# A change to a kernel

A Trainium2 kernel in Tile for eight cores. Each change is traced through the code before it is run; then its result is given, and at the end why.

## The inputs

From the reference program:

~~~python
D_MODEL = 1024
BATCH = 1
SEQ = 2048
DEPTH = 1
CHUNK = 64
Q_BLOCK = 128
HEAD_DIM = 64
D_MIX = D_MODEL
A_HEADS = 8
A_WIDTH = A_HEADS * HEAD_DIM
A_KV_DIM = HEAD_DIM
IDX_HEADS = 4
IDX_DIM = 64
TOPK_MAX = 256
B_HEADS = 8
B_KV_HEADS = 2
B_GROUP = B_HEADS // B_KV_HEADS
B_WIDTH = B_HEADS * HEAD_DIM
WINDOW = 128
WIN_CHUNKS = WINDOW // CHUNK
N_ALIBI = A_HEADS + B_HEADS
ALPHA = (2 * DEPTH) ** 0.25
BETA = (8 * DEPTH) ** -0.25
LN_EPS = 1e-5
SPLITS = (A_WIDTH, A_KV_DIM, A_KV_DIM, A_WIDTH, IDX_HEADS * IDX_DIM, IDX_DIM, IDX_HEADS,
          B_WIDTH, B_KV_HEADS * HEAD_DIM, B_KV_HEADS * HEAD_DIM, B_WIDTH)
IN_COLS = sum(SPLITS)
V_SLICES = (2, 9)
kernel_name = "hybrid_dsa_swa_sink_deepnorm"
_drawn_inputs = setup_float32
def setup_float32(seed: int = 0) -> dict:
    key = jax.random.key(0)
    k_x, k_in, k_out, k_sink, k_g, k_b = jax.random.split(key, 6)
    x = jax.random.normal(k_x, (BATCH, SEQ, D_MODEL), jnp.float32)
    col_scale = np.concatenate([np.full((s,), BETA if i in V_SLICES else 1.0, np.float32)
                                for i, s in enumerate(SPLITS)])
    w_in = (jax.random.normal(k_in, (DEPTH, D_MODEL, IN_COLS), jnp.float32)
            * (D_MODEL ** -0.5) * jnp.asarray(col_scale))
    w_out = jax.random.normal(k_out, (DEPTH, D_MIX, D_MODEL), jnp.float32) * (D_MIX ** -0.5) * BETA
    sinks = jax.random.normal(k_sink, (DEPTH, B_HEADS), jnp.float32) * 0.5
    ln_g = 1.0 + 0.02 * jax.random.normal(k_g, (DEPTH, D_MODEL), jnp.float32)
    ln_b = 0.02 * jax.random.normal(k_b, (DEPTH, D_MODEL), jnp.float32)
    return {"x": x, "w_in": w_in, "w_out": w_out, "sinks": sinks, "ln_g": ln_g, "ln_b": ln_b}
def setup_float32(seed=0):
    import zlib
    import numpy as np
    out = dict(_drawn_inputs(seed))
    spreads = {}
    factors = {}
    for name, (base, spread) in spreads.items():
        noise = np.random.default_rng([zlib.crc32(name.encode()), seed]).standard_normal(out[name].shape)
        drawn = base * np.exp(spread * noise) if base else spread * noise
        out[name] = __import__('jax').numpy.asarray(drawn.astype(out[name].dtype))
    for name, factor in factors.items():
        out[name] = (out[name] * factor).astype(out[name].dtype)
    return out
def setup_inputs():
    return {k: jnp.asarray(v).astype(jnp.bfloat16) for k, v in setup_float32(0).items()}
~~~

## The kernel

This version passes the check below. Parts that the changes do not touch are left out, as marked.

~~~python
import math
from statistics import NormalDist
import numpy as np
import ml_dtypes
import concourse.bass as bass
import concourse.tile as tile
from concourse import mybir
from concourse.kernels.custom_comms.mesh import tile_mesh_einops_device
from concourse.libnrt import PhysicalAddress, get_dma_mask_from_physical
from concourse.replica_groups import logical_to_physical_core_id
BF = mybir.dt.bfloat16
F32 = mybir.dt.float32
ACTF = mybir.ActivationFunctionType
ALU = mybir.AluOpType
AX = mybir.AxisListType
bf = ml_dtypes.bfloat16
# ... lines 17 to 22 left out
SLOPES = np.array([2.0 ** (-8.0 * (i + 1) / 16) for i in range(16)], dtype=np.float32)
SLA, SLB = SLOPES[0::2], SLOPES[1::2]
ALPHA = float(2 ** 0.25)
NEG = -1e18
HO = [0, 2, 4, 6, 1, 3, 5, 7]
# ... lines 28 to 34 left out
def host_consts():
    ident = np.eye(128, dtype=np.float32)
# ... lines 37 to 41 left out
    T, j = q // 128, q % 128
    chunk = 16 * T + 15 - j // 8
    t0 = 64 * chunk + j % 8
# ... lines 45 to 60 left out
    e2 = np.zeros((8, 128, 8, 2, 8), np.float32)
    sl = np.arange(128)
    for r in range(8):
        for cd in range(2):
            for i in range(8):
                t = 64 * (1 - cd) + 8 * r + i
                d = np.maximum(sl - t, 0)
                e2[r, :, :, cd, i] = np.exp(-2.0 * sla[None, :] * d[:, None])
    eb = np.zeros((8, 128, 2, 4, 8), np.float32)
    for r in range(8):
        for i in range(8):
            d = np.abs(64 + 8 * r + i - sl)
            for hh in range(8):
                eb[r, :, hh // 4, hh % 4, i] = np.exp(-SLB[hh] * d)
    vis = np.zeros((128, 16), np.float32)
    for p in range(128):
        vis[p] = np.where(np.arange(16) <= 15 - p // 8, 0.0, NEG)
    nd = NormalDist()
    tab = np.zeros((128, 9, 2), np.float32)
    for t in range(2):
        nk = 1024 * (t + 1)
        for p in range(128):
# ... lines 83 to 85 left out
            ah = 1.1 * math.sqrt(nk / (tg - 1.0) - 1.0)
            al = 1.1 * math.sqrt(max(nk / (n - tg) - 1.0, 0.01))
            z = nd.inv_cdf(1 - kr / n) if kr < n else -3.0
            fh = min(n * (1 - nd.cdf(ah)) - tg, -1.0)
            fl = max(n * (1 - nd.cdf(-al)) - tg, 1.0)
            tab[p, :, t] = [z, ah, -al, tg, -tg, -1e17 if n <= 256 else 1e38, fh, fl, nk / 2 - tg]
    tie = np.zeros((18, 2048), np.float32)
    tie[0] = -((s + 1) // 128 * 128)
    tie[1] = -((s + 1) % 128)
    tsel = np.zeros((18, 128), np.float32)
    tsel[0:2] = EPSZ
    for c in range(16):
        tie[2 + c] = np.where(s // 64 > 16 + c, NEG, 0.0)
        tsel[2 + c, 8 * (15 - c):8 * (15 - c) + 8] = 1.0
# ... lines 100 to 109 stand in the diff
    x, w_in, w_out = ins["x"][0], ins["w_in"][0], ins["w_out"][0]
    out = outs[0][0]
    ov = out.rearrange("(t c r i) d -> t c i r d", t=2, c=16, r=8, i=8)
    oh = out.rearrange("(t c p) d -> t c p d", t=2, c=16)
    SYNC = mybir.DependencyInfo(mybir.DependencyClass.Sync, mybir.DependencyReason.DATA)
    with (
        tc.sbuf_pool(name="pers", bufs=1) as P,
        tc.sbuf_pool(name="work", bufs=2) as W,
        tc.sbuf_pool(name="work1", bufs=1) as W1,
        tc.psum_pool(name="psa", bufs=2) as PSA,
        tc.psum_pool(name="psl", bufs=2) as PSL,
        tc.psum_pool(name="pso", bufs=1) as PSO,
        nc.allow_low_precision("bf16"),
    ):
        def psa():
            return PSA.tile([128, 512], F32, name="ps")
        def psl():
            return PSL.tile([128, 2, 512], F32, name="pl")
        def psbf():
            t = PSA.tile([128, 512], F32, name="ps")
# ... lines 130 to 139 left out
        ident = P.tile([128, 128], BF, name="ident")
        perm = P.tile([128, 128], BF, name="perm")
        nc.sync.dma_start(out=ident[:], in_=C["ident"][:, :])
        pid = nc.sync.partition_id()
        nc.sync.dma_start(out=xk, in_=x[bass.ds(pid * 256, 256), :].rearrange("(a p) d -> p a d", p=128))
        w_qi, _ = loadw("w_qi", 1152, 324)
        w_kv, _ = loadw("w_kv", 512, 128, 4096)
        nc.sync.dma_start(out=perm[:], in_=C["perm"][:, :])
        xq = P.tile([128, 2, 1024], BF, name="xq")
        xv = x.rearrange("(t c r i) d -> t r c i d", t=2, c=16, r=8, i=8)
        for t in range(2):
            nc.sync.dma_start(out=xq[:, t, :], in_=xv[t, bass.ds(pid, 1), :, :, :])
        w_kb, _ = loadw("w_kb", 1988, 256, 5120)
        e2 = P.tile([128, 8, 16], BF, name="e2")
        eb = P.tile([128, 64], BF, name="eb")
        qa = P.tile([128, 8, 256], BF, name="qa")
        R1 = P.tile([128, 8, 2, 256], BF, name="R1")
        nc.sync.dma_start(out=R1[64:72, :, 1, :], in_=C["alk"].rearrange("a (r c) -> a r c", r=8))
        nc.sync.dma_start(out=qa[64:72, :, :], in_=C["alq"][bass.ds(pid, 1), :, :].rearrange("o a (h q) -> (o a) h q", h=8))
# ... lines 159 to 161 left out
        bulk = []
        def loadbig(c0):
            u, o = WOFF[c0]
            v = big[u][:, o:o + 4096].rearrange("p (k c) -> p k c", k=8)
            bulk.append(nc.sync.dma_start(out=v, in_=wv[:, :, c0:c0 + 512]))
            return v
        w_qa = loadbig(0)
        first_bulk = bulk.pop()
        w_gb = loadbig(2244)
        w_ga = loadbig(640)
        w_qb = loadbig(1476)
        bulk.append(nc.sync.dma_start(out=e2[:], in_=C["e2"][bass.ds(pid, 1), :, :].rearrange("o p (h c) -> (o p) h c", h=8)))
# ... lines 174 to 179 stand in the diff
        lg = P.tile([128, 1024], BF, name="lg")
        lb = P.tile([128, 1024], BF, name="lb")
        bulk.append(nc.sync.dma_start(out=lg[:], in_=ins["ln_g"][0:1, :].broadcast_to([128, 1024])))
        bulk.append(nc.sync.dma_start(out=lb[:], in_=ins["ln_b"][0:1, :].broadcast_to([128, 1024])))
        vis = P.tile([128, 16], F32, name="vis")
        nc.gpsimd.dma_start(out=vis[:], in_=C["vis"][:, :])
        tab = P.tile([128, 9, 2], F32, name="tab")
        nc.gpsimd.dma_start(out=tab[:], in_=C["tab"].rearrange("p (c t) -> p c t", t=2))
        sm = P.tile([128, 11], F32, name="sm")
        nc.gpsimd.dma_start(out=sm[:], in_=C["sm"][:, :])
        tsel = P.tile([128, 128], BF, name="tsel")
        nc.vector.memset(tsel[:], 0.0)
        nc.gpsimd.dma_start(out=tsel[0:18, :], in_=C["tsel"][:, :])
        tie = P.tile([128, 2048], BF, name="tie")
        nc.vector.memset(tie[:], 0.0)
        nc.gpsimd.dma_start(out=tie[0:18, :], in_=C["tie"][:, :])
# ... lines 196 to 201 stand in the diff
        fuel = P.tile([128, 512], BF, name="fuel")
        nc.vector.memset(fuel[:], 0.0)
        def keep_warm(n, ps):
            for _ in range(n):
                nc.tensor.matmul(ps, lhsT=fuel[:, 0:128], rhs=fuel[:], start=True, stop=True)
        keep_warm(10, psa()[:])
        xkT = early[:, 2048:4096].rearrange("p (k c) -> p k c", k=8)
        xqT = P.tile([128, 8, 256], BF, name="xqT")
        def xpose(src, dst, idn):
# ... lines 211 to 219 left out
        def projT(ps, lhs, rhs):
            for k in range(8):
                nc.tensor.matmul(ps, lhsT=lhs(k), rhs=rhs[:, k, :], start=(k == 0), stop=(k == 7))
        xpose(xk, xkT, ident)
        S1 = P.tile([64, 2, 256], BF, name="S1")
        nc.gpsimd.memset(R1[64:128, :, 0, :], 0.0)
        ps = psa()
        projT(ps[0:64, 0:256], lambda k: w_qi[:, k, 256:320], xkT)
        projT(ps[0:64, 256:512], lambda k: w_kv[:, k, 0:64], xkT)
        s1 = nc.vector.tensor_copy(S1[:].rearrange("p a c -> p (a c)"), ps[0:64, :])
        S2 = P.tile([128, 648], BF, name="S2")
        R2 = P.tile([128, 8, 648], BF, name="R2")
        with tc.collective(replica_groups=GROUP, shared_outs=[R1[0:64]], sems=1) as cg:
            n1 = cg.remote_dma_broadcast_einops(R1[0:64].rearrange("p r a c -> p r (a c)"), S1[:].rearrange("p a c -> p (a c)"),
                                                remote_sem=cg.sems[0], repeat="R p f -> S p R f")
            xpose(xq, xqT, perm)
            ps = psa()
            projT(ps[:, 0:256], lambda k: w_kb[:, k, 0:128], xkT)
            nc.scalar.copy(S2[:, 0:256], ps[:, 0:256])
# ... lines 239 to 242 left out
            for t in (1, 0):
                ps = psa()
# ... lines 245 to 248 left out
                for h in range(4):
                    eng = nc.vector if t == 1 else nc.gpsimd
                    dgi = eng.tensor_scalar(dg[:, t, h, :], ident[:], wi[:, t, h:h + 1], None, ALU.mult)
                    if t == 1 and h == 0:
                        tc.add_manual_dep(first_bulk.ins, dgi.ins.name, SYNC, reason="behind the first exchange")
# ... lines 254 to 257 left out
            for m in range(2):
                ps = psa()
# ... lines 260 to 262 left out
            cg.wait_inc(cg.sems[0], n1, acquire=[R1[0:64]])
        def values_proj():
            for a in range(2):
                ps = psa()
# ... lines 267 to 277 left out
        def exchange2():
            with tc.collective(replica_groups=GROUP, shared_outs=[R2[:]], sems=1) as cg:
                n2 = cg.remote_dma_broadcast_einops(R2[:], S2[:], remote_sem=cg.sems[0], repeat="R p f -> S p R f")
                cg.wait_inc(cg.sems[0], n2, acquire=[R2[:]])
        def va_blk(b):
            o = 256 + 196 * (b % 2)
            return R2[:, b // 2, o:o + 65]
# ... lines 285 to 287 left out
        NK = [1024, 2048]
        Sc = [P.tile([128, NK[t]], F32, name="Sc%d" % t) for t in range(2)]
# ... lines 290 to 304 left out
        def score_sum(t, sc, R):
            ps = psa()
# ... lines 307 to 320 left out
        def evict_qa(po, u, v, eng):
            eng(qa[0:64, 4 * u + 2 * v:4 * u + 2 * v + 2, :], po[64 * u:64 * u + 64, v].rearrange("p (b q) -> p b q", b=2), 0.125)
        qb = P.tile([128, 32, 2, 4, 8], BF, name="qb")
        nc.gpsimd.memset(qb[0:64, :, 1], 0.0)
        nc.gpsimd.memset(qb[64:128, :, 0], 0.0)
        def wide():
            return PSO.tile([128, 2, 512], F32, name="O")
        def proj_qb():
            po = wide()
            proj_heads(po, w_qb)
            return po
        def proj_heads(po, w):
            for m in range(4):
                projT(po[:, m // 2, 256 * (m % 2):256 * (m % 2) + 256], lambda k: w[:, k, 128 * m:128 * m + 128], xqA)
        def evict_qb(po, kv, u, eng):
            eng(qb[64 * kv:64 * kv + 64, :, kv, u::2, :].rearrange("p c m i -> p m c i"),
                po[64 * u:64 * u + 64, kv, :].rearrange("p (m c i) -> p m c i", m=2, i=8), 0.125)
        gA = P.tile([128, 2, 512], BF, name="gA")
        gB = P.tile([128, 4, 256], BF, name="gB")
        silus = []
        def proj_ga():
            po = wide()
            for t in range(2):
                for k in range(8):
                    nc.tensor.matmul(po[:, t, :], lhsT=xqT[:, k, 128 * t:128 * t + 128], rhs=w_ga[:, k, :],
                                     start=(k == 0), stop=(k == 7))
            return po
        def silu(dst, po):
            silus.append(nc.scalar.activation(dst[:].rearrange("p a b -> p (a b)"), po[:].rearrange("p a b -> p (a b)"), ACTF.Silu))
        def cs(n):
            return n
        Pb = P.tile([128, 32, 64], BF, name="Pb")
        ones = P.tile([128, 64], BF, name="ones")
        nc.gpsimd.memset(ones[:], 1.0)
        vbS = P.tile([128, 16, 128], BF, name="vbS")
        def shift_vb():
            for a in range(2):
                o = 256 + 196 * a + 65
                nc.gpsimd.dma_start(out=vbS[64:128].rearrange("p (r a) d -> p a r d", a=2)[:, a],
                                    in_=R2[0:64, :, o:o + 128])
            nc.gpsimd.memset(vbS[0:64, 0, :], 0.0)
            nc.gpsimd.dma_start(out=vbS[0:64].rearrange("p (r a) d -> p a r d", a=2)[:, 1],
                                in_=R2[64:128, :, 256 + 65:256 + 65 + 128])
# ... lines 364 to 370 stand in the diff
                n = 8 * g + u
                c = cs(n)
                if c == 0:
                    nc.tensor.matmul(ps[:, 64 * u:64 * u + 64], lhsT=R2[:, 0, 0:128], rhs=qb[:, n],
                                     start=True, stop=True)
                    continue
                s0 = 64 * (c - 1)
                r0, o0 = s0 // 256, s0 % 256
                if o0 + 128 <= 256:
                    nc.tensor.matmul(ps[:, 64 * u:64 * u + 64], lhsT=R2[:, r0, o0:o0 + 128], rhs=qb[:, n],
                                     start=True, stop=True)
                else:
                    nc.tensor.matmul(ps[0:64, 64 * u:64 * u + 64], lhsT=R2[:, r0, 192:256], rhs=qb[:, n],
                                     start=True, stop=True)
                    nc.tensor.matmul(ps[64:128, 64 * u:64 * u + 64], lhsT=R2[:, r0 + 1, 0:64], rhs=qb[:, n],
                                     start=True, stop=True)
            return ps
        def window_exp(g, ps):
            pe_ = W.tile([128, 8, 64], BF, name="pe_")
            nc.scalar.activation(pe_[:].rearrange("p a b -> p (a b)"), ps[:], ACTF.Exp)
            nc.gpsimd.tensor_tensor(Pb[:, 8 * g:8 * g + 8, :], pe_[:], eb[:].unsqueeze(1).broadcast_to([128, 8, 64]),
                                    ALU.mult)
        def window_first():
            ps0 = wide()[:, 0, :]
            nc.tensor.matmul(ps0[64:128, 0:64], lhsT=R2[:, 0, 0:64], rhs=qb[:, 0], start=True, stop=True)
            return ps0
        def window_first_exp(ps0):
            nc.gpsimd.memset(Pb[0:64, 0, :], 0.0)
            pe0 = W1.tile([128, 64], BF, name="pe0")
            nc.scalar.activation(pe0[64:128, :], ps0[64:128, 0:64], ACTF.Exp)
            nc.gpsimd.tensor_tensor(Pb[64:128, 0, :], pe0[64:128, :], eb[64:128, :], ALU.mult)
        def window_sums(g, po, pl):
            for u in range(16):
                n = 16 * g + u
                c = cs(n)
                for kv in range(2):
                    if c % 2 == 1:
                        vv = vb_blk((c - 1) // 2, kv)
                    else:
                        vv = vbS[:, c // 2, 64 * kv:64 * kv + 64]
                    for w in range(2):
                        nc.tensor.matmul(po[64 * w:64 * w + 64, 32 * u + 16 * kv:32 * u + 16 * kv + 16], lhsT=vv,
                                         rhs=Pb[:, n, 32 * kv:32 * kv + 32].rearrange("p (m w i) -> p w m i", w=2, i=8)[:, w],
                                         start=True, stop=True, skip_group_check=True)
            for w in range(2):
                nc.tensor.matmul(pl[64 * w:64 * w + 64, :], lhsT=ones[:],
                                 rhs=Pb[:, 16 * g:16 * g + 16, :].rearrange("p n (m w i) -> p w n m i", w=2, i=8)[:, w],
                                 start=True, stop=True, skip_group_check=True)
# ... lines 419 to 427 stand in the diff
            nc.scalar.activation(rc[:], rc[:], ACTF.Exp, scale=-1.0)
        def window_out(g, w):
            tmp = W1.tile([128, 512], F32, name="tmp")
            nc.vector.scalar_tensor_tensor(tmp[:], w[0], 1.0 / ALPHA, w[3][:], ALU.mult, ALU.mult)
            nc.gpsimd.tensor_tensor(yB[:, 16 * g:16 * g + 16],
                                    tmp[:].rearrange("p (c j i) -> p c j i", j=4, i=8),
                                    gB[:, :, 128 * g:128 * g + 128].rearrange("p j (c i) -> p c j i", i=8), ALU.mult)
        PB = [P.tile([128, 7168], BF, name="early"), P.tile([128, 4096], BF, name="big0"),
              P.tile([128, 4096], BF, name="big1"), P.tile([128, 8192], BF, name="big2")]
# ... lines 437 to 445 left out
        def Pv(t, b):
            u, o = off[t, b]
            return PB[u][:, o:o + 8 * NQ[t][b]].rearrange("p (h q) -> p h q", h=8)
        def attn_logits(t, b, masked):
            nq = NQ[t][b]
            ps2 = psl()
            for g in range(2):
                lv = ps2[:, g, 0:4 * nq].rearrange("p (h q) -> p h q", h=4)
                nc.tensor.matmul(lv, lhsT=R1[0:72, b // 2, 1, 128 * (b % 2):128 * (b % 2) + 128],
                                 rhs=qa[0:72, 4 * g:4 * g + 4, 128 * t:128 * t + nq], start=True, stop=not masked)
                if masked:
                    nc.tensor.matmul(lv, lhsT=sel[t][:, 128 * b:128 * b + 128], rhs=hide[:, :, 0:nq], start=False, stop=True)
            return ps2
        def attn_exp(t, b, ps2):
            nq = NQ[t][b]
            nc.scalar.activation(Pv(t, b).rearrange("p (g h) q -> p g (h q)", g=2), ps2[:, :, 0:4 * nq], ACTF.Exp)
            if b >= 8 * t:
                nc.gpsimd.tensor_tensor(Pv(t, b)[:, :, nq - 16:nq], Pv(t, b)[:, :, nq - 16:nq], e2[:], ALU.mult)
        I32 = mybir.dt.int32
# ... lines 465 to 471 left out
        V = nc.vector
        TT = V.tensor_tensor
        def st(name, shape, dt=F32):
            return P.tile([128] + shape, dt, name=name)[:]
        LH = st("LH", [2, 2, 2])
        X = [st("X%d" % u, [2, 2]) for u in range(2)]
        E = st("E", [2, 2])
# ... lines 479 to 525 left out
        def search_init(lin, HP, LN):
# ... lines 527 to 538 left out
            TT(c2, LH[:, 1, 0, :], LH[:, 0, 0, :], ALU.subtract)
            V.tensor_scalar(c2, c2, 0.05, None, ALU.mult)
            TT(c1, LH[:, 0, 0, :], c2, ALU.add)
            TT(c2, LH[:, 1, 0, :], c2, ALU.subtract)
            TT(c1, c1, lin[:, 0, :], ALU.max)
            TT(X[0][:, 0, :], c1, c2, ALU.min)
        def remember(it):
            x_ = X[it % 2]
            TT(e_, x_[:, 1, :], x_[:, 1, :], ALU.mult)
            V.tensor_scalar(m3, e_, 16.0, None, ALU.is_le)
            V.copy_predicated(E, m3.unsqueeze(1).broadcast_to([128, 2, 2]), x_)
        def search_pass(it, bg):
            x_, xn = X[it % 2], X[(it + 1) % 2]
            f = x_[:, 1, :]
            count(x_)
            if it > 0:
                xp = X[(it - 1) % 2]
                TT(e_, xp[:, 1, :], xp[:, 1, :], ALU.mult)
                bg()
                V.tensor_scalar(m3, e_, 16.0, None, ALU.is_le)
                V.tensor_scalar(LH[:, :, 1, :], LH[:, :, 1, :], GAM, None, ALU.mult)
                V.copy_predicated(E, m3.unsqueeze(1).broadcast_to([128, 2, 2]), xp)
            TT(f[:, 0:1], cA, tab[:, 4, 0:1], ALU.add)
            V.scalar_tensor_tensor(f[:, 1:2], cS, -0.5, tab[:, 8, 1:2], ALU.mult, ALU.add)
            if it < NP - 1:
                V.tensor_scalar(m2[:, 0, :], f, 0.0, None, ALU.is_gt)
                V.tensor_scalar(m2[:, 1, :], f, 0.0, None, ALU.is_le)
                V.copy_predicated(LH, m2.unsqueeze(2).broadcast_to([128, 2, 2, 2]),
                                  x_.unsqueeze(1).broadcast_to([128, 2, 2, 2]))
                interpolate(xn[:, 0, :])
            else:
                remember(it)
        sel = [P.tile([128, NK[t]], BF, name="sel%d" % t) for t in range(2)]
        NM = 7
        mT = P.tile([128, NM, 128], BF, name="mT")
        Wt = [P.tile([128, NK[t]], F32, name="Wt%d" % t) for t in range(2)]
        cat = P.tile([128, 2, 9], F32, name="cat")
        nE = st("nE", [2])
        c16 = P.tile([128, 16], F32, name="c16")
# ... lines 578 to 588 stand in the diff
                V.tensor_scalar(sel[t][:, sl], Sc[t][:, sl], T, None, ALU.is_lt)
        def mask_T():
            pt = psl()[:, 0, :].bitcast(BF).rearrange("p (k c) -> p k c", k=8)
            for b in range(NM):
                nc.tensor.transpose(pt[:, b, :], sel[1][:, 128 * b:128 * b + 128], ident[:])
            V.tensor_scalar(mT[:], pt[:, 0:NM, :], -1.0, 1.0, ALU.mult, ALU.add)
        def attn_mult(b):
            TT(Pv(1, b), Pv(1, b), mT[:, b, :].unsqueeze(1).broadcast_to([128, 8, 128]), ALU.mult)
        def attn_pv(t, O, b, start, stop):
            nq = NQ[t][b]
            for p_, h in enumerate(HO):
                nc.tensor.matmul(O[h // 4][0:nq, 65 * (h % 4):65 * (h % 4) + 65], lhsT=Pv(t, b)[:, p_, :],
# ... lines 601 to 619 stand in the diff
                nc.tensor.matmul(po[n2], lhsT=ident[:], rhs=xq[:, t, sl], start=True, stop=False)
                for k in range(4):
                    nc.tensor.matmul(po[n2], lhsT=yBT[t][:, k, :], rhs=wo[:, 4 + k, sl], start=False, stop=False)
        def out_transpose(ygs, pl):
            pts, yTs = [], []
            for g in range(2):
                pt = pl[:, g, :].bitcast(BF).rearrange("p (k c) -> p k c", k=8)
                for k in range(2):
                    nc.tensor.transpose(pt[:, k, :], ygs[g][:, 128 * k:128 * k + 128], perm[:])
                pts.append(pt)
            for g in range(2):
                yT = W1.tile([128, 2, 128], BF, name="yT%d" % g)
                nc.scalar.copy(yT[:], pts[g][:, 0:2, :])
                yTs.append(yT)
            return yTs
        def out_second(po, yTs):
            for g in range(2):
                for n2 in range(2):
                    for k in range(2):
                        nc.tensor.matmul(po[n2], lhsT=yTs[g][:, k, :], rhs=wo[:, 2 * g + k, 512 * n2:512 * n2 + 512],
                                         start=False, stop=(g == 1 and k == 1))
        def layer_norm(t, po):
            sd = W.tile([128, 2, 6], F32, name="sd")
            for n2 in range(2):
                V.bn_stats(sd[:, n2, :], po[n2])
            mv = W.tile([128, 2], F32, name="mv")
            V.bn_aggr(mv[:], sd[:])
            rs = W.tile([128, 1], F32, name="rs")
            after_table(nc.scalar.activation(rs[:], mv[:, 1:2], ACTF.Ln, bias=zc[:, 3:4]))
            nc.scalar.activation(rs[:], rs[:], ACTF.Exp, scale=-0.5)
            nm = W.tile([128, 1], F32, name="nm")
            V.scalar_tensor_tensor(nm[:], mv[:, 0:1], -1.0, rs[:], ALU.mult, ALU.mult)
            yn = [W1.tile([128, 512], BF, name="yn%d" % u) for u in range(2)]
            yo = [W.tile([128, 512], BF, name="yo%d" % u) for u in range(2)]
            for n2 in range(2):
                sl = slice(512 * n2, 512 * n2 + 512)
                nc.scalar.activation(yn[n2][:], po[n2], ACTF.Identity, bias=nm[:], scale=rs[:])
                TT(yn[n2][:], yn[n2][:], lg[:, sl], ALU.mult)
                TT(yo[n2][:], yn[n2][:], lb[:, sl], ALU.add)
            return yo
        def ship(t, yo, cc):
            evs = [every[t][u][:, :, :, :] for u in range(2)]
            for arm in tc.SwitchCoreId([mybir.EngineType.Pool, mybir.EngineType.SP], n=512):
# ... lines 663 to 674 left out
                else:
                    to = PhysicalAddress.from_phys(phys[0], node_id=arm.node_id_4)
                    for u in range(2):
                        cc.remote_dma(every[t][u][:, rank - 1, :, :], yo[u][:], remote_sem=cc.sems[2 * t + u], pid=to.pnc,
                                      routing_id=to.rid, dma_engine_mask=masks[rank])
        yBT = [P.tile([128, 4, 128], BF, name="yBT%d" % t) for t in range(2)]
# ... lines 681 to 686 left out
        def load_table():
            p = nc.scalar.preload_act_table_set("natural_log_exp_and_others")
            for i in silus:
                tc.add_manual_dep(p.ins, i.ins.name, NOSYNC, reason="tables")
            table.append(p)
        def after_table(i):
            tc.add_manual_dep(i.ins, table[0].ins.name, NOSYNC, reason="tables")
        with tc.manual_schedule(engines={ENG.PE, ENG.DVE, ENG.Activation}):
            order = [(1, 0), (1, 1), (0, 0), (0, 1), (1, 2), (1, 3)]
            Rs, L, S, WL = {}, {}, {}, {}
            for n, (t, sc) in enumerate(order):
                Rs[n], f = score_dots(t, sc)
                if n == 0:
                    for d in bulk:
                        tc.add_manual_dep(d.ins, f.ins.name, SYNC, reason="bulk loads behind the first exchange")
# ... lines 702 to 715 left out
            gb_ = psl()
            proj_heads(gb_, w_gb)
            S["q"] = psl()
            proj_heads(S["q"], w_qb)
            ga_ = proj_ga()
            search_init(*sst)
            def before(it):
                if it == 1:
                    S["qa"] = psl()
                    proj_qa(S["qa"])
# ... lines 726 to 729 left out
                elif it == 5:
                    L[0] = attn_logits(1, 0, False)
                    L[1] = attn_logits(1, 1, False)
            mul, mulv = nc.scalar.mul, V.tensor_scalar_mul
            def acts(it):
                if it == 0:
                    silu(gB, gb_)
                elif it == 1:
                    evict_qb(S["q"], 1, 0, mul)
                    evict_qb(S["q"], 1, 1, mul)
                    evict_qb(S["q"], 0, 0, mul)
                elif it == 2:
                    silu(gA, ga_)
                    load_table()
                elif it == 3:
                    window_exp(0, WL[0])
                    WL[2] = window_logits(2)
                    window_first_exp(WL["f"])
                    window_exp(1, WL[1])
                    WL[3] = window_logits(3)
                    evict_qa(S["qa"], 0, 0, mul)
# ... lines 751 to 757 stand in the diff
                elif it == 5:
                    attn_exp(1, 0, L[0])
                    L[2] = attn_logits(1, 2, False)
                    window_recip(S["w"])
                elif it == 6:
                    S["w1"] = window_sums(1, psa()[:], psa()[:])
                    attn_exp(1, 1, L[1])
                    L[3] = attn_logits(1, 3, False)
                    attn_exp(1, 2, L[2])
                    L[4] = attn_logits(1, 4, False)
                elif it == 7:
                    ww = wide()
                    S["po"] = [ww[:, 0, :], ww[:, 1, :]]
                    out_first(0, S["po"])
                    attn_exp(1, 3, L[3])
            def dves(it):
                if it == 2:
                    evict_qb(S["q"], 0, 1, mulv)
                elif it == 3:
                    evict_qa(S["qa"], 1, 0, mulv)
# ... lines 778 to 789 stand in the diff
                acts(it)
            V.tensor_scalar(nE, E[:, 0, :], -PEN, None, ALU.mult)
# ... lines 792 to 797 stand in the diff
                nc.gpsimd.tensor_tensor(Wt[1][:, sl], Sc[1][:, sl], Wt[1][:, sl], ALU.subtract)
            window_recip(S["w1"])
            V.max(cat[:, 0, 1:9], Wt[0][:])
            L[5] = attn_logits(1, 5, False)
            keep_warm(4, S["w1"][1])
            attn_exp(1, 4, L[4])
            L[6] = attn_logits(1, 6, False)
            attn_exp(1, 5, L[5])
            attn_exp(1, 6, L[6])
            extract_T(0)
            V.max(c16[:, 8:16], Wt[1][:, 1024:2048])
            window_out(1, S["w1"])
            wfin(1)
            V.max(c16[:, 0:8], Wt[1][:, 0:1024])
            V.max(cat[:, 1, 1:9], c16[:])
            extract_T(1)
            O = [psa()[:], psa()[:]]
            def masked(t, b):
                attn_exp(t, b, attn_logits(t, b, True))
            masked(0, 0)
            masked(0, 1)
            for b in range(2, 8):
                masked(0, b)
                attn_pv(0, O, b - 2, b == 2, False)
            mask_T()
# ... lines 823 to 828 stand in the diff
                for b in range(NM):
                    attn_mult(b)
                yT = out_transpose(yg, psl())
                masked(1, 9)
                masked(1, 10)
                out_second(S["po"], yT)
                O = [psa()[:], psa()[:]]
                seq = [0, 7, 1, 8, 2, 9, 3, 10, 4, 11, 5, 12, 6, 13, 14, 15]
                done = 0
                for b in range(11, 16):
                    masked(1, b)
# ... lines 840 to 845 stand in the diff
                out_first(1, po)
                for c in seq[done:]:
                    attn_pv(1, O, c, False, c == 15)
                tr = wide()
# ... lines 850 to 855 stand in the diff
~~~

## The check

Each version is built for the chip and then run in the instruction-level simulator with its race detector on. The run must end, and the outputs must be finite and agree with the reference within bounds. A version can fail by a data race, a semaphore race, a deadlock, NaN or inf, wrong values, a read of memory that it has not written, or a refusal by the build. The simulator fills memory that was never written with NaN and refuses most reads of bytes that still belong to an earlier tile. Tile gives a tile its slot at its first write; tiles of one tag take their slots in the order in which the code first writes them, while other ready work may be reordered; a deadlock over slots is found when the kernel is built.

## Change 1, to the kernel above

~~~diff
--- before.py
+++ after.py
@@ -100,10 +100,18 @@
     hide = np.zeros((128, 4, 128), np.float32)
     for q_ in range(128):
         hide[q_, :, q_] = -1e9
+    tq = np.zeros((8, 128, 2), np.float32)
+    ebl = np.zeros((8, 64, 128), np.float32)
+    for r in range(8):
+        tq[r, :, 0], tq[r, :, 1] = t0[0:128] + 8 * r, t0[128:256] + 8 * r
+        for hh in range(8):
+            for i in range(8):
+                ebl[r, 8 * hh + i] = -SLB[hh] * np.abs(64 + 8 * r + i - sl)
     sm = np.tile(np.array([1, -1, 0, 1, 2, 3, 4, 5, 6, 7, 8], np.float32)[None], (128, 1))
     return dict(ident=ident.astype(bf), perm=perm.astype(bf), alq=alq.reshape(8, 8, 2048).astype(bf), alk=alk.astype(bf),
                 e2=e2.reshape(8, 128, 128).astype(bf), eb=eb.reshape(8, 128, 64).astype(bf),
-                vis=vis, tab=tab.reshape(128, 18), tie=tie.astype(bf), tsel=tsel.astype(bf), hide=hide.reshape(128, 512).astype(bf), sm=sm)
+                vis=vis, tab=tab.reshape(128, 18), tie=tie.astype(bf), tsel=tsel.astype(bf), hide=hide.reshape(128, 512).astype(bf), sm=sm,
+                tq=tq, ebl=ebl, pos=s.astype(np.float32)[None])
 def kernel(tc, ins, outs):
     nc = tc.nc
     C = {k: nc.inline_tensor(v, name="cst_" + k) for k, v in host_consts().items()}
@@ -174,6 +182,10 @@
         bulk.append(nc.sync.dma_start(out=eb[:], in_=C["eb"][bass.ds(pid, 1), :, :].rearrange("o p c -> (o p) c")))
         hide = P.tile([128, 4, 128], BF, name="hide")
         bulk.append(nc.sync.dma_start(out=hide[:], in_=C["hide"].rearrange("p (a q) -> p a q", a=4)))
+        tq = P.tile([128, 2], F32, name="tq")
+        bulk.append(nc.sync.dma_start(out=tq[:], in_=C["tq"][bass.ds(pid, 1), :, :].rearrange("o p c -> (o p) c")))
+        ebl = P.tile([64, 128], F32, name="ebl")
+        bulk.append(nc.sync.dma_start(out=ebl[:], in_=C["ebl"][bass.ds(pid, 1), :, :].rearrange("o p c -> (o p) c")))
         wo = P.tile([128, 8, 1024], BF, name="wo")
         bulk.append(nc.sync.dma_start(out=wo[:, 0:4, :], in_=w_out[0:512, :].rearrange("(k p) c -> p k c", p=128)))
         bulk.append(nc.sync.dma_start(out=wo[:, 4:8, :], in_=w_out[512:1024, :].rearrange("(k p) c -> p k c", p=128)))
@@ -196,6 +208,18 @@
         sk = P.tile([128, 4], BF, name="sk")
         for u in range(2):
             nc.gpsimd.dma_start(out=sk[64 * u:64 * u + 64, :], in_=ins["sinks"][0:1, u::2].broadcast_to([64, 4]))
+        Z = P.tile([128, 2, 5], F32, name="Z")
+        skc = P.tile([128, 4], F32, name="skc")
+        skn = P.tile([128, 4], F32, name="skn")
+        onef = P.tile([128, 1], F32, name="onef")
+        nc.gpsimd.memset(onef[:], 1.0)
+        nc.gpsimd.tensor_scalar(skc[:], sk[:], -60.0, 40.0, ALU.max, ALU.min)
+        nc.gpsimd.tensor_tensor(skn[:], sk[:], skc[:], ALU.subtract)
+        nc.gpsimd.tensor_scalar(skn[:], skn[:], 0.0, -1.0, ALU.is_equal, ALU.mult)
+        for j in range(3):
+            nc.gpsimd.tensor_tensor(skn[:, 0:1], skn[:, 0:1], skn[:, j + 1:j + 2], ALU.add)
+        for t in range(2):
+            nc.gpsimd.tensor_scalar(Z[:, t, 4:5], skn[:, 0:1], 4.0, None, ALU.add)
         warm = P.tile([128, 1], F32, name="warm")
         nc.gpsimd.memset(warm[:], 0.0)
         nc.scalar.activation(warm[:], warm[:], ACTF.Silu)
@@ -364,7 +388,7 @@
             nc.gpsimd.dma_start(out=vbS[0:64].rearrange("p (r a) d -> p a r d", a=2)[:, 0, 1:8],
                                 in_=R2[64:128, 0:7, 452 + 65:452 + 65 + 128])
         yB = P.tile([128, 32, 4, 8], BF, name="yB")
-        es = P.tile([128, 4], F32, name="es")
+        es = P.tile([128, 4, 8], F32, name="es")
         def window_logits(g):
             ps = psa()
             for u in range(8):
@@ -419,9 +443,12 @@
             ls = W1.tile([128, 16, 4, 8], F32, name="ls")
             rc = W1.tile([128, 512], F32, name="rc")
             return po, pl, ls, rc
-        def window_ls(w):
-            nc.vector.tensor_tensor(w[2][:], w[1].rearrange("p (c j i) -> p c j i", j=4, i=8),
-                                    es[:].unsqueeze(1).unsqueeze(3).broadcast_to([128, 16, 4, 8]), ALU.add)
+        wsum = [P.tile([128, 1], F32, name="wsum%d" % t) for t in range(2)]
+        def window_ls(w, t):
+            nc.vector.scalar_tensor_tensor(w[2][:].rearrange("p c j i -> p c (j i)"), w[1].rearrange("p (c s) -> p c s", c=16), 0.0,
+                                           es[:].rearrange("p j i -> p (j i)").unsqueeze(1).broadcast_to([128, 16, 32]), ALU.add, ALU.add,
+                                           accum_out=wsum[t][:])
+            nc.gpsimd.tensor_scalar(Z[:, t, 3:4], wsum[t][:], 1e19, None, ALU.is_gt)
         def window_recip(w):
             rc = w[3]
             after_table(nc.scalar.activation(rc[:], w[2][:].rearrange("p c j i -> p (c j i)"), ACTF.Ln))
@@ -578,11 +605,18 @@
         def pen(h):
             sl = slice(1024 * h, 1024 * h + 1024)
             nc.scalar.activation(Wt[1][:, sl], Sc[1][:, sl], ACTF.Relu, bias=nE[:, 1:2], scale=PEN)
+        jj, sb = st("jj", [2]), st("sb", [2])
+        def search_check():
+            nc.gpsimd.tensor_scalar(jj, E[:, 1, :], -1.0, 4.25, ALU.mult, ALU.add)
+            nc.gpsimd.tensor_scalar(jj, jj, 12582912.0, -12582912.0, ALU.add, ALU.add)
+            nc.gpsimd.tensor_tensor(sb, E[:, 1, :], E[:, 1, :], ALU.mult)
+            nc.gpsimd.tensor_scalar(sb, sb, 16.0, None, ALU.is_gt)
+            nc.gpsimd.tensor_tensor(sb, sb, tab[:, 5, :], ALU.mult)
+            nc.gpsimd.tensor_scalar(Z[:, :, 2], sb, 0.0, 1.0, ALU.max, ALU.min)
         def extract_T(t):
             V.tensor_copy(cat[:, t, 0:1], E[:, 0, t:t + 1])
-            jj, T, o9 = st("jj%d" % t, [1]), st("T%d" % t, [1]), st("o9%d" % t, [9])
-            V.tensor_scalar(jj, E[:, 1, t:t + 1], -1.0, 4.0, ALU.mult, ALU.add)
-            V.scalar_tensor_tensor(o9, sm[:, 2:11], jj, cat[:, t, :], ALU.is_equal, ALU.mult, accum_out=T)
+            T, o9 = st("T%d" % t, [1]), st("o9%d" % t, [9])
+            V.scalar_tensor_tensor(o9, sm[:, 2:11], jj[:, t:t + 1], cat[:, t, :], ALU.is_equal, ALU.mult, accum_out=T)
             TT(T, T, tab[:, 5, t:t + 1], ALU.min)
             for u in range(t + 1):
                 sl = slice(1024 * u, 1024 * u + 1024)
@@ -601,19 +635,114 @@
                                  rhs=va_blk(b), start=(start and h % 4 == 0), stop=stop,
                                  skip_group_check=True)
         every = [[nc.dram_tensor("every%d%d" % (t, u), [16, 7, 8, 512], BF) for u in range(2)] for t in range(2)]
+        lc = [P.tile([128, 8], F32, name="lc%d" % t) for t in range(2)]
+        flag = [P.tile([1, 1], I32, name="flag%d" % t) for t in range(2)]
+        junk4 = P.tile([128, 4], F32, name="junk4")
         def normalise(t, O):
             ygs = []
+            rl = W.tile([128, 8], F32, name="rl")
+            Ovs = [O[g][:, 0:260].rearrange("p (h e) -> p h e", e=65) for g in range(2)]
             for g in range(2):
-                rl = W.tile([128, 4], F32, name="rl%d" % g)
+                V.tensor_scalar(lc[t][:, 4 * g:4 * g + 4], Ovs[g][:, :, 64], 1e-30, 1e30, ALU.max, ALU.min)
+            V.reciprocal(rl[:], lc[t][:])
+            for g in range(2):
                 ya = W1.tile([128, 4, 64], F32, name="ya%d" % g)
                 yg = W.tile([128, 256], BF, name="yg%d" % g)
-                Ov = O[g][:, 0:260].rearrange("p (h e) -> p h e", e=65)
-                V.reciprocal(rl[:], Ov[:, :, 64])
-                TT(ya[:], Ov[:, :, 0:64], rl[:].unsqueeze(2).broadcast_to([128, 4, 64]), ALU.mult)
+                TT(ya[:], Ovs[g][:, :, 0:64], rl[:, 4 * g:4 * g + 4].unsqueeze(2).broadcast_to([128, 4, 64]), ALU.mult)
                 V.scalar_tensor_tensor(yg[:], ya[:].rearrange("p h e -> p (h e)"), 1.0 / ALPHA,
                                        gA[:, t, 256 * g:256 * g + 256], ALU.mult, ALU.mult)
                 ygs.append(yg)
+            for g in range(2):
+                V.scalar_tensor_tensor(junk4[:], Ovs[g][:, :, 64], 0.0, lc[t][:, 4 * g:4 * g + 4], ALU.add, ALU.not_equal,
+                                       accum_out=Z[:, t, g:g + 1])
             return ygs
+        def raise_flag(t, O):
+            ps = O[0][0:1, 300:305]
+            nc.tensor.matmul(ps, lhsT=onef[:], rhs=Z[:, t, :], start=True, stop=True, skip_group_check=True)
+            V.reduce_max(flag[t][:], ps, axis=AX.X)
+            return nc.values_load(flag[t][0:1, 0:1])
+        def recompute(t, po, Op, S_):
+            nk, nb, fl = NK[t], NK[t] // 128, "p a b -> p (a b)"
+            V.tensor_copy(Wt[t][:], Sc[t][:])
+            for _ in range(32):
+                V.max(c16[:, 0:8], Wt[t][:])
+                V.match_replace(out=Wt[t][:], in_to_replace=c16[:, 0:8], in_values=Wt[t][:], imm_value=-3e38)
+            V.tensor_scalar(sel[t][:], Wt[t][:], -1e38, None, ALU.is_gt)
+            V.scalar_tensor_tensor(sel[t][:], Sc[t][:], -1e17, sel[t][:], ALU.is_lt, ALU.max)
+            skb, skf = W1.tile([64, 1], BF, name="skb"), W1.tile([64, 1], F32, name="skf")
+            for hh in range(8):
+                nc.sync.dma_start(out=skb[8 * hh:8 * hh + 8, :], in_=ins["sinks"][0:1, hh:hh + 1].broadcast_to([8, 1]))
+            V.tensor_copy(skf[:], skb[:])
+            Lw = Wt[1][0:64, 0:512].rearrange("p (c s) -> p c s", c=4)
+            Pw = PB[0][0:64, 0:512].rearrange("p (c s) -> p c s", c=4)
+            mw, lw, ew = (W1.tile([64, 4], F32, name=n) for n in ("mw", "lw", "ew"))
+            tr_ = S_[:, 1, :].bitcast(BF).rearrange("p (k c) -> p k c", c=64)
+            def b4(v):
+                return v[:].unsqueeze(2).broadcast_to([64, 4, 128])
+            for n0 in range(16 * t, 16 * t + 16, 4):
+                for u in range(4):
+                    n = n0 + u
+                    k0 = 64 * (n - 1)
+                    for hf in range(2):
+                        kk = max(k0 + 64 * hf, 0)
+                        nc.tensor.matmul(S_[0:64, 0, 128 * u + 64 * hf:128 * u + 64 * hf + 64],
+                                         lhsT=qb[:, n].rearrange("p a b c -> p (a b c)"),
+                                         rhs=R2[:, kk // 256, kk % 256:kk % 256 + 64], start=True, stop=True,
+                                         skip_group_check=True)
+                TT(Lw, S_[0:64, 0, :].rearrange("p (c s) -> p c s", c=4), ebl[:].unsqueeze(1).broadcast_to([64, 4, 128]), ALU.add)
+                if n0 == 0:
+                    V.memset(Lw[:, 0, 0:64], -1e30)
+                V.reduce_max(mw[:], Lw, axis=AX.X)
+                V.tensor_scalar(mw[:], mw[:], skf[:], None, ALU.max)
+                TT(Lw, Lw, b4(mw), ALU.subtract)
+                nc.scalar.activation(Lw, Lw, ACTF.Exp)
+                nc.scalar.activation(ew[:], mw[:], ACTF.Exp, bias=skf[:], scale=-1.0)
+                V.reduce_sum(lw[:], Lw, axis=AX.X)
+                TT(lw[:], lw[:], ew[:], ALU.add)
+                V.reciprocal(lw[:], lw[:])
+                TT(Pw, Lw, b4(lw), ALU.mult)
+                for u in range(4):
+                    nc.tensor.transpose(tr_[:, u, :], Pw[:, u, :], ident[0:64, 0:64])
+                V.tensor_copy(Pb[:, n0:n0 + 4, :], tr_[:, 0:4, :])
+            window_sums(t, S_[:, 0, :], S_[:, 1, :])
+            for j in range(4):
+                V.scalar_tensor_tensor(yBT[t][:, j, :].rearrange("p (c i) -> p c i", i=8),
+                                       S_[:, 0, :].rearrange("p (c j i) -> p c j i", j=4, i=8)[:, :, j, :], 1.0 / ALPHA,
+                                       gB[:, j, 128 * t:128 * t + 128].rearrange("p (c i) -> p c i", i=8), ALU.mult, ALU.mult)
+            out_first(t, po)
+            D = Wt[0][:] if t == 0 else Sc[1][:]
+            L = Wt[1][:, 0:nk]
+            nc.sync.dma_start(out=D, in_=C["pos"][0:1, 0:nk].broadcast_to([128, nk]))
+            V.tensor_scalar(D, D, tq[:, t:t + 1], None, ALU.subtract)
+            V.scalar_tensor_tensor(D, D, -1.0, D, ALU.mult, ALU.max)
+            Pn = PB[0][:, 0:nk]
+            PT = PB[0][:, 2048:2048 + nk].rearrange("p (b q) -> p b q", q=128)
+            ygs = [W.tile([128, 256], BF, name="yg%d" % g) for g in range(2)]
+            mx, l1 = W1.tile([128, 1], F32, name="mx"), W1.tile([128, 1], F32, name="l1")
+            for h in range(8):
+                for u in range(t + 1):
+                    sl = slice(1024 * u, 1024 * u + 1024)
+                    for v in range(2):
+                        nc.tensor.matmul(S_[:, v, :], lhsT=qa[0:64, HO.index(h), 128 * t:128 * t + 128],
+                                         rhs=R1[0:64, 4 * u + 2 * v:4 * u + 2 * v + 2, 1, :], start=True, stop=True)
+                    V.scalar_tensor_tensor(L[:, sl], D[:, sl], -float(SLA[h]), S_[:].rearrange(fl), ALU.mult, ALU.add)
+                V.scalar_tensor_tensor(L, sel[t][:], -1e30, L, ALU.mult, ALU.add)
+                V.reduce_max(mx[:], L, axis=AX.X)
+                V.tensor_scalar(mx[:], mx[:], -1.0, None, ALU.mult)
+                nc.scalar.activation(Pn, L, ACTF.Exp, bias=mx[:], accum_out=l1[:])
+                trs = S_[:].rearrange(fl).bitcast(BF).rearrange("p (k c) -> p k c", c=128)
+                for b in range(nb):
+                    nc.tensor.transpose(trs[:, b, :], Pn[:, 128 * b:128 * b + 128], ident[:])
+                V.tensor_copy(PT, trs[:, 0:nb, :])
+                oh_ = Op[:, 64 * h:64 * h + 64]
+                for b in range(nb):
+                    nc.tensor.matmul(oh_, lhsT=PT[:, b, :], rhs=va_blk(b)[:, 0:64], start=(b == 0), stop=(b == nb - 1),
+                                     skip_group_check=True)
+                V.reciprocal(l1[:], l1[:])
+                V.tensor_scalar(l1[:], l1[:], 1.0 / ALPHA, None, ALU.mult)
+                V.scalar_tensor_tensor(ygs[h // 4][:, 64 * (h % 4):64 * (h % 4) + 64], oh_, l1[:],
+                                       gA[:, t, 64 * h:64 * h + 64], ALU.mult, ALU.mult)
+            out_second(po, out_transpose(ygs, S_))
         def out_first(t, po):
             for n2 in range(2):
                 sl = slice(512 * n2, 512 * n2 + 512)
@@ -751,7 +880,7 @@
                 elif it == 4:
                     ww = wide()
                     S["w"] = window_sums(0, ww[:, 0, :], ww[:, 1, :])
-                    after_table(nc.scalar.activation(es[:], sk[:], ACTF.Exp))
+                    after_table(nc.scalar.activation(es[:], skc[:].unsqueeze(2).broadcast_to([128, 4, 8]), ACTF.Exp))
                     window_exp(2, WL[2])
                     window_exp(3, WL[3])
                     evict_qa(S["qa"], 0, 1, mul)
@@ -778,12 +907,12 @@
                 elif it == 4:
                     evict_qa(S["qa"], 1, 1, mulv)
                 elif it == 5:
-                    window_ls(S["w"])
+                    window_ls(S["w"], 0)
                 elif it == 6:
                     window_out(0, S["w"])
                     wfin(0)
                 elif it == 7:
-                    window_ls(S["w1"])
+                    window_ls(S["w1"], 1)
             for it in range(NP):
                 before(it)
                 search_pass(it, lambda: dves(it))
@@ -792,6 +921,7 @@
             V.tensor_scalar(Wt[0][:], Sc[0][:], E[:, 0, 0:1], -1e30, ALU.is_ge, ALU.mult)
             pen(1)
             pen(0)
+            search_check()
             TT(Wt[0][:], Sc[0][:], Wt[0][:], ALU.add)
             for h in (1, 0):
                 sl = slice(1024 * h, 1024 * h + 1024)
@@ -823,6 +953,7 @@
             attn_pv(0, O, 6, False, False)
             attn_pv(0, O, 7, False, True)
             yg = normalise(0, O)
+            bad0 = raise_flag(0, O)
             with tc.collective(replica_groups=GROUP, shared_outs=[e[:, :, :, :] for ee in every for e in ee], sems=4) as cc:
                 masked(1, 7)
                 masked(1, 8)
@@ -840,6 +971,8 @@
                     for c in seq[done:done + 2]:
                         attn_pv(1, O, c, c == 0, False)
                     done += 2
+                with tc.If(bad0 > 0):
+                    recompute(0, S["po"], psl()[:, 0, :], psl())
                 yo = layer_norm(0, S["po"])
                 ship(0, yo, cc)
                 po = [psl()[:, 0, :], psl()[:, 0, :]]
@@ -850,6 +983,9 @@
                 yg = normalise(1, O)
                 keep_warm(2, tr[:, 0, :])
                 yT = out_transpose(yg, wide())
+                bad1 = raise_flag(1, O)
                 out_second(po, yT)
+                with tc.If(bad1 > 0):
+                    recompute(1, po, psa()[:], wide())
                 yo = layer_norm(1, po)
                 ship(1, yo, cc)
~~~

### Trace

1. The diff, hunk by hunk.
 - Host constants: `tq` [8,128,2], `ebl` [8,64,128], `pos` [1,2048], all fp32.
 - Loads: SBUF `tq`, `ebl` on the sync queue, appended to `bulk`.
 - Sinks: `Z` [128,2,5], `skc`, `skn`, `onef`, on GpSimd.
 - `es` grows to [128,4,8]; `window_ls` gains `t`, an accumulator output `wsum[t]` and a write of `Z[:, t, 3:4]`.
 - `search_check` writes a shared `jj`, `sb` and `Z[:, :, 2]`; `extract_T` reads `jj[:, t:t + 1]`.
 - `normalise` clamps the denominators into `lc[t]`, uses one `rl`, writes `Z[:, t, 0:2]`.
 - `raise_flag`: an fp32 matmul into `O[0][0:1, 300:305]`, a reduce into `flag[t]`, a register load.
 - `recompute` under `tc.If`, using tags pl, ps, O, yg, yT and W1 scratch.
 - Call sites: the `es` activation, two `window_ls` calls, `search_check`, two flags, two `If` blocks.

2. Host shapes. `t0` is the 256-long array built from `T, j`, so `t0[0:128]` and `t0[128:256]` each fill 128 rows. `sl = np.arange(128)` fits the 128 columns of `ebl`. `s` already indexes 2048 positions in `tie`. The loads take slice `[ds(pid,1)]`, giving [128,2] and [64,128] in fp32 on both sides, so no cast is asked of a sync-queue DMA.

3. `Z` column 4. `sk` is written on both 64-partition halves before the clamp. For an in-range sink, `skn` is (0 == 0) * -1 = -1. The loop j = 0, 1, 2 adds columns 1, 2, 3 into column 0: -2, -3, -4. Adding 4.0 gives 0. Every instruction uses the same partitions throughout, so the Q7-core ordering hazard that the Trainium skill's GPSIMD page describes does not involve another core's partitions.

4. `window_ls`. Output and inputs are all [128,16,32]; `w[1]` is the one PSUM tensor, `es` is in SBUF. Does the denominator change? (pl + 0.0) + es equals the old sum, since es repeats exp(sink) over the 8 queries; the clamp is idle for sinks of scale 0.5. `es` is written at it == 4 and `window_ls` first runs at it == 5. All 512 columns of `w[1]` come from the two `w` matmuls over partition halves, so no unwritten value enters the accumulator. `wsum[0]` and `wsum[1]` are separate tiles, and 1e19 is far above a sum of these exponentials.

5. `search_check`. Does the new `jj` alter the choice? For integer f, 4.25 - f, for instance 4.25 at f = 0, becomes 12582916 after the first add and 4 after the second. At f = -4 it gives 8, at f = 4 it gives 0; these match `sm[:, 2:11]` = 0..8. A half-integer f rounds to an integer too. `search_check()` stands after the last search pass and before both `extract_T` calls; Tile orders Vector's E write, GpSimd's read and Vector's jj read. For f² at most 16, `sb` is 0; for n at most 256 the factor -1e17 is clamped to 0. Whether every row of this draw reached |f| <= 4 depends partly on left-out search lines; a row that did not would take the recompute branch.

6. `normalise`. `lc` columns 0:4 and 4:8 are written before `V.reciprocal(rl[:], lc[t][:])`. A denominator inside [1e-30, 1e30] is unchanged, so `not_equal` yields 0 and both accumulators are 0. Is the accumulator a sum rather than a fold with op1? The existing `o9` line uses `ALU.mult` with `accum_out=T` to pick one of nine; a product would be zero, so it adds. Each instruction has one PSUM tensor.

7. `raise_flag`. For t = 0, `Z[:, 0, 0:5]` has columns 0 and 1 from `normalise`, 2 from `search_check`, 3 from `window_ls(S["w"], 0)`, 4 from the setup; for t = 1 likewise with `S["w1"]`. All 128 x 5 are written, and `onef` too. Output columns 300:305 lie past 260 in the same bank. Does `start=True` ruin O? By the Trainium skill's PSUM page it clears bits, not data, and only in that bank and the written quadrant. The last `attn_pv` already stopped, and `normalise` has read O. The PE write after Vector reads in the same bank is an ordinary Tile dependency, as is the reduce after it. A sum of zeros stored as int32 is 0, so the branch is not entered.

8. PSUM slots for t = 0. Tag pl has 2 slots. By the first `If`, the pl tiles of `masked(1, 7..15)` and the transpose have been consumed by `attn_exp` or the copies, so `S_` and `Op` get both. Afterwards `po = [psl()..., psl()...]` takes them again, after the block's last accesses. `S["po"]` keeps the only O slot, and the block asks for none. The current `O` pair keeps both ps slots; the block asks for no ps either.

9. PSUM slots for t = 1. Here `po` holds both pl slots, and the block takes `psa()` and `wide()`. The ps slot comes from the `O` pair, whose last access is the flag's reduce on O[0], before the `If`. The `tr` tile ends at `keep_warm(2, tr[:, 0, :])`, then `out_transpose`'s wide tile ends at the scalar copies. So the block's wide tile has a slot, and no waiter holds what it waits for.

10. Tags yg and yT. yg0 uses: `normalise(0)`, recompute, `normalise(1)`, recompute, over 2 slots; the third needs the first, read by `out_transpose` long before. yT0 has 1 slot; `out_second(S["po"], yT)` precedes the first block and `out_second(po, yT)` the second. `window_sums` inside the block also makes `ls` and `rc` that are never written; with slots given at first write, neither asks for a slot.

11. Operands inside `recompute`, which must build even when skipped. `Pw[:, u, :]` is [64,128] with a 64x64 identity, output [128,64] bf16 in PSUM. `trs` holds 16 x 128 bf16 = 4096 bytes, two banks, each transpose 256 bytes in one. `Pb[:, n0:n0+4, :]` matches `tr_[:, 0:4, :]`. For n0 = 0, `kk = max(-64, 0)` = 0 and columns 0:64 of that chunk are set to -1e30; for n = 31, kk reaches 1984, block 7, columns 192:256. Matmul rows of 512 fit a bank.

12. Data touched by the block at t = 0. It overwrites `PB[0]` columns 0:1024 and 2048:3072 while `attn_pv(1, ...)` still has six blocks to read. Whether those lie there is in the left-out `off` lines; it only matters with the branch taken. A skipped branch leaves `S["po"]` as `out_second` made it.

13. Space grows by about 2 KiB per partition, of which `ebl` is 512 bytes; the total cannot be formed from the printed lines.

14. Weighing. The riskiest new access is the flag matmul into O[0]'s bank, closed by its column range, by the finished reads in `normalise` and by Tile's bank ordering. The slot counts close for both blocks. What stays open is the hidden map of `PB[0]`, should the flag rise, and the space total. The forecast is a pass.

Verdict before the run: it passes the check (chance of passing: 71 in 100).

### Result

The version passed the check.

## Why change 1 passed

A near version was refused by the build:

~~~text
AssertionError: tensor_scalar on nc.gpsimd: op0=not_equal and op1=bypass must each be one of bypass, add, subtract, mult, max, min, is_equal, is_gt, is_ge, is_le, is_lt, the Pool engine's TENSOR_SCALAR op set (neuron-cc: NCC_IXCG966 "Instruction engine check failed (Pool)"; a bit-vector op pair is a Vector-engine-only form there, NCC_IBIR766). not_equal and the bit-vector ops run on nc.vector.tensor_scalar; divide, pow, mod and abs_max on neither engine's tensor_scalar
~~~

From that version to this one (the hunks that bear on the fault; 3 others are left out):

~~~diff
--- before.py
+++ after.py
@@ -216,9 +216,9 @@
         nc.gpsimd.tensor_scalar(skc[:], sk[:], -60.0, 40.0, ALU.max, ALU.min)
         nc.gpsimd.tensor_tensor(skn[:], sk[:], skc[:], ALU.subtract)
-        nc.gpsimd.tensor_scalar(skn[:], skn[:], 0.0, None, ALU.not_equal)
+        nc.gpsimd.tensor_scalar(skn[:], skn[:], 0.0, -1.0, ALU.is_equal, ALU.mult)
         for j in range(3):
             nc.gpsimd.tensor_tensor(skn[:, 0:1], skn[:, 0:1], skn[:, j + 1:j + 2], ALU.add)
         for t in range(2):
-            nc.gpsimd.tensor_copy(Z[:, t, 4:5], skn[:, 0:1])
+            nc.gpsimd.tensor_scalar(Z[:, t, 4:5], skn[:, 0:1], 4.0, None, ALU.add)
         warm = P.tile([128, 1], F32, name="warm")
         nc.gpsimd.memset(warm[:], 0.0)
@@ -706,13 +706,14 @@
                 V.tensor_copy(Pb[:, n0:n0 + 4, :], tr_[:, 0:4, :])
             window_sums(t, S_[:, 0, :], S_[:, 1, :])
-            V.scalar_tensor_tensor(yB[:, 16 * t:16 * t + 16], S_[:, 0, :].rearrange("p (c j i) -> p c j i", j=4, i=8), 1.0 / ALPHA,
-                                   gB[:, :, 128 * t:128 * t + 128].rearrange("p j (c i) -> p c j i", i=8), ALU.mult, ALU.mult)
-            V.tensor_copy(yBT[t][:].rearrange("p j (c i) -> p j c i", i=8),
-                          yB[:, 16 * t:16 * t + 16].rearrange("p c j i -> p j c i"))
+            for j in range(4):
+                V.scalar_tensor_tensor(yBT[t][:, j, :].rearrange("p (c i) -> p c i", i=8),
+                                       S_[:, 0, :].rearrange("p (c j i) -> p c j i", j=4, i=8)[:, :, j, :], 1.0 / ALPHA,
+                                       gB[:, j, 128 * t:128 * t + 128].rearrange("p (c i) -> p c i", i=8), ALU.mult, ALU.mult)
             out_first(t, po)
             D = Wt[0][:] if t == 0 else Sc[1][:]
             L = Wt[1][:, 0:nk]
             nc.sync.dma_start(out=D, in_=C["pos"][0:1, 0:nk].broadcast_to([128, nk]))
-            V.tensor_scalar(D, D, tq[:, t:t + 1], 0.0, ALU.subtract, ALU.abs_max)
+            V.tensor_scalar(D, D, tq[:, t:t + 1], None, ALU.subtract)
+            V.scalar_tensor_tensor(D, D, -1.0, D, ALU.mult, ALU.max)
             Pn = PB[0][:, 0:nk]
             PT = PB[0][:, 2048:2048 + nk].rearrange("p (b q) -> p b q", q=128)
~~~

The easiest place to break is the sink test on GpSimd, since each of its operations must belong to the engine's set. The near version wrote `nc.gpsimd.tensor_scalar(skn[:], skn[:], 0.0, None, ALU.not_equal)`, and the message names exactly that pair: `op0=not_equal and op1=bypass`. It lists what Pool's tensor_scalar may use, and `not_equal` is absent.

The passing version writes `ALU.is_equal, ALU.mult` with 0.0 and -1.0, both in the list. An unclipped sink then gives -1 instead of 0, so the column sum runs from -4 upward, and `nc.gpsimd.tensor_scalar(Z[:, t, 4:5], skn[:, 0:1], 4.0, None, ALU.add)` returns it to a count of clipped sinks: 0 when none is.

The remaining `ALU.not_equal` sits in `normalise` on Vector, in a scalar_tensor_tensor, outside this message. The same message rules out `abs_max` on either engine's tensor_scalar; the near version's `ALU.subtract, ALU.abs_max` became a subtract and a max of D with its negative. The build stopped at the first refusal, so whether the other rewritten lines (`yBT` and those in the 3 hunks left out) would have been refused is not shown. The rule comes from the message.

On a chip. No chip run of this version is shown, and a pass in the simulator leaves that open.

The trace in hindsight. The forecast was right, but the trace never tested GpSimd operations against a permitted set. Step 3 gave the right arithmetic (-1, then -4, plus 4.0 gives 0) and considered only core ordering; step 11 checked shapes and banks of `recompute`, not its operations. So the nearest risk was passed over.

Step 12's "six blocks to read" holds: `for b in range(11, 16)` passes five times and each pass adds 2 to `done`, so 10 of the 16 entries of `seq` are used before the first `If`. Step 13 is false in "about 2 KiB": the new tiles, less those they replace, hold under 1 KiB per partition before padding.

Steps 8 to 10 on slots are borne out by the build. The pass settles the space doubt of step 13. It shows the build accepts `recompute`; whether a flag rose in the run is not printed, so the values that branch would give, and the `PB[0]` overlap, are not shown by the result.

To carry over. When a change adds tensor_scalar work on GpSimd, check op0 and op1 of each call against Pool's permitted set, and when a comparison is inverted to fit it, recount the constant that brings the sum back to zero.
